# A change to a kernel

A Trainium2 kernel in raw Bass. Each change is traced through the code before it is run; then its result is given, and at the end why.

## The inputs

From the reference program:

~~~python
D_MODEL = 1024
BATCH = 1
SEQ = 1024
DEPTH = 1
CHUNK = 64
HEAD_DIM = 64
A_Q_HEADS = 8
A_KV_HEADS = 2
A_GROUP = A_Q_HEADS // A_KV_HEADS
WINDOW = 128
WIN_CHUNKS = WINDOW // CHUNK
KEY_SPAN = WIN_CHUNKS * CHUNK
B_HEADS = 4
B_V_DIM = 2 * HEAD_DIM
Q_BLOCK = 128
D_FF = 4 * D_MODEL
PLE_DIM = 256
NUM_BUCKETS = 32
MAX_DISTANCE = 128
N_BIAS_HEADS = A_Q_HEADS + B_HEADS
A_Q_W = A_Q_HEADS * HEAD_DIM
A_KV_W = A_KV_HEADS * HEAD_DIM
B_QK_W = B_HEADS * 2 * HEAD_DIM
B_V_W = B_HEADS * B_V_DIM
IN_W = A_Q_W + 2 * A_KV_W + 2 * B_QK_W + B_V_W
MIX_W = A_Q_W + B_V_W
EPS = 1e-6
kernel_name = "hybrid_swa_sink_diffattn_block"
_drawn_inputs = setup_inputs
def setup_inputs(seed: int = 0) -> dict:
    key = jax.random.key(seed)
    ks = jax.random.split(key, 20)
    f32 = jnp.float32
    nrm = lambda k, shape, s: jax.random.normal(k, shape, f32) * s
    gain = lambda k, shape: 1.0 + 0.05 * jax.random.normal(k, shape, f32)
    return {
        "x": nrm(ks[0], (BATCH, SEQ, D_MODEL), 1.0),
        "p": nrm(ks[1], (DEPTH, BATCH, SEQ, PLE_DIM), 1.0),
        "attn_norm_g": gain(ks[2], (DEPTH, D_MODEL)),
        "w_in": nrm(ks[3], (DEPTH, D_MODEL, IN_W), D_MODEL ** -0.5),
        "rel_bias": nrm(ks[4], (NUM_BUCKETS, N_BIAS_HEADS), 0.5),
        "sinks": nrm(ks[5], (DEPTH, A_Q_HEADS), 1.0),
        "lam_q1": nrm(ks[6], (DEPTH, HEAD_DIM), 0.1),
        "lam_k1": nrm(ks[7], (DEPTH, HEAD_DIM), 0.1),
        "lam_q2": nrm(ks[8], (DEPTH, HEAD_DIM), 0.1),
        "lam_k2": nrm(ks[9], (DEPTH, HEAD_DIM), 0.1),
        "subln_g": gain(ks[10], (DEPTH, B_V_DIM)),
        "w_out": nrm(ks[11], (DEPTH, MIX_W, D_MODEL), MIX_W ** -0.5),
        "mlp_norm_g": gain(ks[12], (DEPTH, D_MODEL)),
        "w_up": nrm(ks[13], (DEPTH, D_MODEL, D_FF), D_MODEL ** -0.5),
        "w_down": nrm(ks[14], (DEPTH, D_FF, D_MODEL), D_FF ** -0.5),
        "ple_norm_g": gain(ks[15], (DEPTH, D_MODEL)),
        "w_ple_gate": nrm(ks[16], (DEPTH, D_MODEL, D_MODEL), D_MODEL ** -0.5),
        "w_ple_proj": nrm(ks[17], (DEPTH, PLE_DIM, D_MODEL), PLE_DIM ** -0.5),
        "final_norm_g": gain(ks[18], (D_MODEL,)),
    }
def setup_inputs(seed=0):
    import zlib
    import numpy as np
    out = dict(_drawn_inputs(seed))
    spreads = {}
    factors = {'sinks': 8.0, 'lam_q1': 104.816, 'lam_k2': 101.248, 'ple_norm_g': 23.09, 'lam_k1': 2.943}
    for name, (base, spread) in spreads.items():
        noise = np.random.default_rng([zlib.crc32(name.encode()), seed]).standard_normal(out[name].shape)
        drawn = base * np.exp(spread * noise) if base else spread * noise
        out[name] = __import__('jax').numpy.asarray(drawn.astype(out[name].dtype))
    for name, factor in factors.items():
        out[name] = (out[name] * factor).astype(out[name].dtype)
    return out
~~~

## The kernel

This version passes the check below. Parts that the changes do not touch are left out, as marked.

~~~python
from contextlib import ExitStack
import numpy as np
import concourse.bass as bass
from concourse import mybir
ALU = mybir.AluOpType
ACT = mybir.ActivationFunctionType
F32 = mybir.dt.float32
F32R = mybir.dt.float32r
AX_X = mybir.AxisListType.X
P = 128
T = 1024
D = 1024
DT = D // P
TT = T // P
# ... lines 15 to 36 left out
B11, T1, T2, B22, T3, T4, B21 = range(7)
UP = (B11, T1, T2, B21, T3, B22, T4)
STREAMED = (B11, T1, B21, B22, T4)
# ... lines 40 to 95 left out
def build(nc, x, p, attn_norm_g, w_in, rel_bias, sinks, lam_q1, lam_k1, lam_q2, lam_k2, subln_g, w_out,
          mlp_norm_g, w_up, w_down, ple_norm_g, w_gate, w_ple, final_norm_g, onehot, out):
    ctx = ExitStack()
    with ctx:
# ... lines 100 to 106 left out
        def sem(name):
            return ctx.enter_context(nc.semaphore(name))
# ... lines 109 to 188 left out
        ps = ctx.enter_context(nc.psum_tensor("ps", [P, 8 * 512], F32))
        def bank(b, n=1):
            return ps[:, 512 * b:512 * (b + n)]
# ... lines 192 to 233 left out
        stat = sem("stat")
        mean_ok, pow_ok = sem("mean_ok"), sem("pow_ok")
        diag_ok, rs_ps, rstd_ok = sem("diag_ok"), sem("rs_ps"), sem("rstd_ok")
# ... lines 237 to 244 left out
        b_rd, b_c, b_a = sem("b_rd"), sem("b_c"), sem("b_a")
        b_t, b_at = sem("b_t"), sem("b_at")
        b_o, b_oc, b_sq = sem("b_o"), sem("b_oc"), sem("b_sq")
        b_mean, b_rt, b_on = sem("b_mean"), sem("b_rt"), sem("b_on")
        sp_hi, sp_lo = sem("sp_hi"), sem("sp_lo")
        a_s, a_r, a_k, a_n, a_m = sem("a_s"), sem("a_r"), sem("a_k"), sem("a_n"), sem("a_m")
        a_e, a_d, a_rd, a_nr = sem("a_e"), sem("a_d"), sem("a_rd"), sem("a_nr")
        a_t, a_at, a_o = sem("a_t"), sem("a_at"), sem("a_o")
        a_hi, a_lo = sem("a_hi"), sem("a_lo")
        h_back, h_back2 = sem("h_back"), sem("h_back2")
        act_hi, act_ok = sem("act_hi"), sem("act_ok")
        sq_t, sq_ok = sem("sq_t"), sem("sq_ok")
        z_pos, z_sq = sem("z_pos"), sem("z_sq")
        t_ok, s_dve, s_pool = sem("t_ok"), sem("s_dve"), sem("s_pool")
        op_hi, op_lo = sem("op_hi"), sem("op_lo")
        p_done, dn_free = sem("p_done"), sem("dn_free")
        raw_x_full = [sem("raw_x_full0"), sem("raw_x_full1")]
        up_copied, up_third, up_sum = sem("up_copied"), sem("up_third"), sem("up_sum")
        b11_hi, b21_hi, b12_ok, b22_hi = sem("b11_hi"), sem("b21_hi"), sem("b12_ok"), sem("b22_hi")
        sums_raw, sums_hi, sums_ready = sem("sums_raw"), sem("sums_hi"), sem("sums_ready")
        b11_lo, t_lo, b21_lo, b22_lo = sem("b11_lo"), sem("t_lo"), sem("b21_lo"), sem("b22_lo")
        lo_saved = [sem(f"lo_saved{n}") for n in range(len(STREAMED))]
        lo_in = [sem("lo_in0"), sem("lo_in1")]
        ple_in, ple_tr, ple_hi_ok, ple_lo_ok = sem("ple_in"), sem("ple_tr"), sem("ple_hi_ok"), sem("ple_lo_ok")
        pw_full = [sem("pw_full0"), sem("pw_full1")]
        pw_hi, pw_lo = sem("pw_hi"), sem("pw_lo")
        ple_done, gt_r, gt_s, gt_m = sem("ple_done"), sem("gt_r"), sem("gt_s"), sem("gt_m")
        h_gain = sem("h_gain")
        y_tr, y_act, y_dve = sem("y_tr"), sem("y_act"), sem("y_dve")
        half_mm, h_last, sq_last = sem("half_mm"), sem("h_last"), sem("sq_last")
        part_ok = sem("part_ok")
        y_out_sp, y_out_act = sem("y_out_sp"), sem("y_out_act")
        block = ctx.enter_context(nc.Block())
        def half_of(r):
            return slice(r * HALF, (r + 1) * HALF)
        def u_tokens(u, t, j0=0, j1=DT):
            return u[t // 4][:, j0 * HALF:j1 * HALF].rearrange("p (j t) -> p j t", t=HALF)[
                :, :, t % 4 * P:(t % 4 + 1) * P]
        def done(name, half):
            return JOB_DONE[name, half]
        def wait_taken(engine, name, half):
            engine.wait_ge(job_free[JOB_BANK[name, half]], JOB_TURN[name, half] + 1)
        def block_end(b):
            for h_ in range(B_HEADS):
                for name, first in ((f"V{h_}", v_block(h_)), (f"K{h_}", k_block(h_)), (f"Q{h_}", q_block(h_))):
                    if b == first:
                        return JOB_DONE[name, 1]
            for r in range(2):
                if b == KA_BLOCK[r]:
                    return JOB_DONE["AK", r]
                if b == VA_BLOCK[r]:
                    return JOB_DONE["AV", r]
                if 0 <= b - QA_BLOCK[r] < 4:
                    return JOB_DONE[f"AQ{b - QA_BLOCK[r]}", r]
            if b >= OUT1:
                return JOB_DONE[f"O{OUT_ORDER[b - OUT1]}", 1]
            return JOB_DONE[f"O{b - OUT0}", 0]
        def stage_block(g, n):
            return MLP0 + 7 * g + n
        def up_product(c, n):
            return stage_block(2 * c, n)
        def product(c, n):
            return stage_block(2 * c + 1, n)
        def raw_count(n):
            return 16 * MLP0 + 128 + 32 * (n + 1)
        def a22_slot(g):
            return (g // 2 + g) % 2
        def stream(c, i):
            return 5 * c + i
        def stream_count(m):
            return 16 * sum(k % 2 == m % 2 for k in range(4, m + 1))
        def up_hi_at(x):
            return (B11, B21, B22, T4, T1, T2, T3).index(x) * 2 * T
        def up_lo_at(c, x):
            if x in STREAMED:
                return stream(c, STREAMED.index(x)) % 2 * 2 * T
            return {T2: 2, T3: 3}[x] * 2 * T
        def down_bank(c, n, i):
            a, b, third, d = pairs_of(c)
            pair = ((a, d), (third, b))[n % 2][i // 2]
# ... lines 325 to 331 stand in the diff
        def kview(w):
            return w.rearrange("(k p) n -> p k n", p=P)
        win_v, wout_v, wgate_v = kview(w_in), kview(w_out), kview(w_gate)
        wup_v, wdown_v, wple_v = kview(w_up), kview(w_down), kview(w_ple)
        wout_a = w_out.rearrange("(k p) n -> p k n", p=HD)
        @block.sync
        def _(sp):
            def raw(s):
                return w_raw[:, s * D:(s + 1) * D].rearrange("p (k m) -> p k m", m=P)
            def load(b, s, src, wait=True):
                if wait:
                    sp.wait_ge(lo_done, b - 1)
                for k in range(0, DT, 4):
                    sp.dma_start(raw(s)[:, k:k + 4, :], src[:, k:k + 4, :]).then_inc(raw_full[s], 16)
            def load_in(b, col, wait=True):
                load(b, b % 2, win_v[:, :, col:col + P], wait)
            def load_v(hh):
                load_in(v_block(hh), 1792 + hh * P, wait=hh > 0)
            def load_k(hh):
                load_in(k_block(hh), 1280 + hh * P, wait=hh > 0)
            def load_q(hh):
                load_in(q_block(hh), 768 + hh * P)
            def load_aq(j, r):
                b = QA_BLOCK[r] + j
                sp.wait_ge(lo_done, b - 1)
                for g in range(2):
                    c = (4 * g + j) * HD
                    sp.dma_start(raw(b % 2)[:, :, g * HD:(g + 1) * HD], win_v[:, :, c:c + HD]
                                 ).then_inc(raw_full[b % 2], 16)
            def load_out(j, r, b=None):
                b = OUT0 + j if r == 0 else b
                cols = slice(j * P, (j + 1) * P)
                sp.wait_ge(lo_done, b - 1)
                sp.dma_start(raw(b % 2)[:, 4:8, :], wout_v[:, 4:8, cols]).then_inc(raw_full[b % 2], 16)
                for g in range(2):
                    sp.dma_start(raw(b % 2)[g * HD:(g + 1) * HD, 0:4, :], wout_a[:, 4 * g:4 * g + 4, cols]
                                 ).then_inc(raw_full[b % 2], 16)
            for t in range(TT):
                sp.dma_start(x_raw[:, t * D:(t + 1) * D], x[0, t * P:(t + 1) * P, :]).then_inc(x_in[t], 16)
                if t == 0:
                    for i, g in enumerate((attn_norm_g[0], mlp_norm_g[0], ple_norm_g[0], final_norm_g)):
                        sp.dma_start(g_rows[8 * i:8 * i + 8, :], g.rearrange("(j q) -> j q", q=P)).then_inc(g_in, 16)
                    sp.dma_start(g_rows[32:33, :], subln_g[0].rearrange("(j q) -> j q", j=1)).then_inc(g_in, 16)
                if t == 2:
                    load_v(0)
                if t == 3:
                    load_k(0)
            for c in range(4):
                h0 = 4 * (c % 2) + 2 * (c // 2)
                sp.dma_start(sink[:, 2 * c:2 * c + 2], sinks[0, h0:h0 + 2].partition_broadcast(P)).then_inc(misc_in, 16)
            for i, l in enumerate((lam_q1, lam_k1, lam_q2, lam_k2)):
                sp.dma_start(lam_in[:, i * HD:(i + 1) * HD], l[0].partition_broadcast(P)).then_inc(misc_in, 16)
            def read_band(i, dst, read):
                band = line_rows[i * P * LINE:(i + 1) * P * LINE - P].rearrange("(q l) -> q l", l=LINE - 1)
                sp.dma_start(dst, band[:, P - 1:P - 1 + 256]).then_inc(read, 16)
            sp.wait_ge(ln_sb, 2)
            sp.dma_start(line_once[0:A_HEADS, :], lines[0:A_HEADS, 0:LINE]).then_inc(ln_out, 16)
            sp.dma_start(line_once[A_HEADS:12, :], lines[A_HEADS:12, LINE:2 * LINE]).then_inc(ln_out, 16)
            sp.wait_ge(ln_out, 32)
            sp.dma_start(line_rows.rearrange("(i q l) -> i q l", q=P, l=LINE),
                         line_once.unsqueeze(1).to_broadcast([12, P, LINE])).then_inc(ln_rows, 16)
            load_q(0)
            load_v(1)
            sp.wait_ge(ln_rows, 16)
            sp.wait_ge(lam_p, 1)
            for i in range(B_HEADS):
                read_band(A_HEADS + i, bias_b[:, i * 256:(i + 1) * 256], bias_b_in)
            sp.wait_ge(x_h, TT)
            sp.dma_start(h_save, x_t[:, :]).then_inc(h_saved, 16)
            load_k(1)
            load_q(1)
            sp.wait_ge(x_lo, TT // 2)
            for i in range(A_HEADS):
                c = a_place(i) * 256
                read_band(i, bias_a[:, c:c + 256], bias_a_in)
            load_v(2)
            load_k(2)
            load_q(2)
            load_v(3)
            load_k(3)
# ... lines 412 to 451 left out
            for i, j in enumerate(OUT_ORDER):
                load_out(j, 1, OUT1 + i)
                if i == 4:
                    sp.wait_ge(b11_lo, 4)
# ... lines 456 to 460 left out
            sp.wait_ge(t_lo, 13)
            save_lo(1, up_lo[:, 2 * T:4 * T])
            sp.wait_ge(t_lo, 16)
            save_lo(4, t4_lo[:, :])
            sp.wait_ge(b21_lo, 4)
            save_lo(2, up_lo[:, 0:2 * T])
            for c in range(CHUNKS):
# ... lines 468 to 479 left out
                else:
                    sp.wait_ge(b22_lo, 4)
# ... lines 482 to 548 left out
        def _(pool):
# ... lines 550 to 657 left out
            def clear_acc(stats):
                pool.wait_ge(stat, stats)
# ... lines 660 to 726 left out
        def _(act):
# ... lines 728 to 743 left out
            def take_rstd(n, bank_):
                act.wait_ge(rs_ps, n)
                nc.scalar.copy(rstd[:, :], bank(bank_, 2)).then_inc(rstd_ok, 1)
# ... lines 747 to 775 left out
            def exp_b(u, t):
# ... lines 777 to 779 left out
                nc.scalar.activation(e_at(k, t)[:, 0:n], ps[:, s0:s0 + n], ACT.Exp, bias=nmax[:, m:m + 1],
                                     accum_out=den_t[:, m:m + 1]).then_inc(b_e, 1)
            def evac_b(u):
# ... lines 783 to 785 left out
                nc.scalar.copy(at_at(k)[:, 0:n], ps[:, s0:s0 + n]).then_inc(b_at, 1)
            def take_b(u):
# ... lines 788 to 792 left out
                nc.scalar.activation(o, ps[:, o0:o0 + P], ACT.Copy, scale=rden[:, r:r + 1]).then_inc(b_oc, 1)
                act.wait_ge(b_oc, u + 1)
                nc.scalar.activation(o_sq[:, :], o, ACT.Square, accum_out=ssq_b[:, c:c + 1]).then_inc(b_sq, 1)
            def exp_a(v):
                s, c0 = v % 2, first_key(v)
                act.wait_ge(a_m, v + 1)
                for m in range(4):
                    c = m * 256
                    nc.scalar.activation(e_a[s][:, c + c0:c + 256], ps[:, s_a(v) + c + c0:s_a(v) + c + 256], ACT.Exp,
# ... lines 802 to 804 left out
            def evac_a(v):
                c0 = HALF if v < 2 else 0
                act.wait_ge(a_t, v + 1)
                nc.scalar.copy(at_a[v % 2][:, c0:T], ps[:, s_a(v) + c0:s_a(v) + T]).then_inc(a_at, 1)
            def a_tiles(u, v):
                return u_tokens(u, v // 2, 2 * (v % 2), 2 * (v % 2) + 2)
            def hi_a(v):
                act.wait_ge(a_o, v + 1)
                nc.scalar.copy(a_tiles(u_hi, v), ps[:, s_a(v):s_a(v) + 256].rearrange("p (j t) -> p j t", t=P)
# ... lines 814 to 888 left out
            def t_piece(i, n):
                x = T_ORDER[n]
                o = up_hi_at(x) + i * HALF
                act.wait_ge(sums_raw, 4 * i + (n + 1 if x != T2 else 4))
                nc.scalar.copy(up_hi[:, o:o + HALF], bank(T_BANK[x])).then_inc(sums_hi, 1)
# ... lines 894 to 908 left out
            for n, j in enumerate(OUT_ORDER):
# ... lines 910 to 921 left out
                if n % 2 == 0:
                    if j >= 2:
                        act.wait_ge(sums_raw, 4 * (j - 2) + 4)
                        act.wait_ge(t_lo, 4 * (j - 1))
# ... lines 926 to 943 left out
            def round_down(c, n, ready, count):
# ... lines 945 to 949 left out
                else:
                    raw = block_raw[RAW[(B11, T1, T2, B22, T3, T4, B21)[n]]][:, :]
# ... lines 952 to 960 left out
            def copy_third(c):
                _, _, third, _ = pairs_of(c)
                act.wait_ge(blk_done, up_product(c, 1) + 1 - DONE0)
                nc.scalar.copy(block_raw[RAW[T4]][:, :], bank(2 * third, 2)).then_inc(up_third, 1)
# ... lines 965 to 1011 left out
            round_block(block_lo[RAW[T1]], r21[:, :], z_sq, 4 * CHUNKS)
# ... lines 1013 to 1078 left out
        def _(pe):
# ... lines 1080 to 1138 left out
            nc.tensor.transpose(ps[:, 7 * 512:7 * 512 + 33], g_rows[0:33, :], ident[0:33, 0:33]).then_inc(g_tr, 1)
# ... lines 1140 to 1152 left out
            for i in range(2):
                pe.wait_ge(x_h, 3 + i)
                nc.tensor.matmul(ps[0:12, (1 + 2 * i) * 512:(1 + 2 * i) * 512 + LINE], relb[:, :],
# ... lines 1156 to 1175 left out
            pe.wait_ge(rstd_ok, 1)
            for half in range(2):
                project("Q0", half, q_block(0), range(DT))
            def score_b(u):
# ... lines 1180 to 1186 left out
                for c in range(0, n, HALF):
                    w = min(HALF, n - c)
                    for t in range(2):
                        rows, s0 = slice(t * HD, (t + 1) * HD), s_at(k, t) + c
                        mm = nc.tensor.matmul(ps[:, s0:s0 + w], q_b[hh % 2][rows, ORDER[k] * P:(ORDER[k] + 1) * P],
# ... lines 1192 to 1194 left out
            def trans_b(u):
                k = u % TT
                pe.wait_ge(b_a, u + 1)
                for n in range(ORDER[k] + 1):
                    o = s_at(k, 0) + n * P
                    mm = nc.tensor.transpose(ps[:, o:o + P], e_at(k, 0)[:, n * P:(n + 1) * P], ident[:, :])
                mm.then_inc(b_t, 1)
            def pv_b(u):
# ... lines 1203 to 1208 left out
                for n in range(ORDER[k] + 1):
                    mm = nc.tensor.matmul(ps[:, o:o + P], at_at(k)[:, n * P:(n + 1) * P],
# ... lines 1211 to 1221 left out
            def score_a(v):
# ... lines 1223 to 1237 left out
                for jj in range(2):
                    for g in range(2):
                        rows, c = slice(g * HD, (g + 1) * HD), s_a(v) + g * HALF + jj * 256
                        mm = nc.tensor.matmul(ps[:, c + c0:c + 256], aq[2 * s + jj][rows, i * P:(i + 1) * P],
                                              ak[rows, (i - 1) * P + c0:(i + 1) * P], start=True, stop=True)
                mm.then_inc(a_s, 1)
            def trans_a(v):
# ... lines 1245 to 1247 left out
                for kt in range(0 if v >= 2 else 1, 2):
                    for m in range(4):
                        o = s_a(v) + kt * HALF + m * P
                        e = e_a[v % 2][:, m * 256 + kt * P:m * 256 + (kt + 1) * P]
                        mm = nc.tensor.transpose(ps[:, o:o + P], e, ident[:, :])
                mm.then_inc(a_t, 1)
            def pv_a(v):
# ... lines 1255 to 1259 left out
                for kt in range(kt0, 2):
                    for g in range(2):
                        c = (i - 1 + kt) * P + g * HD
                        mm = nc.tensor.matmul(ps[g * HD:(g + 1) * HD, s_a(v):s_a(v) + 256], av[:, c:c + HD],
# ... lines 1264 to 1281 left out
                if hh in (1, 2) and p == 14:
                    turn_o(hh - 1, 0)
                if hh in (1, 2) and p == 18:
                    turn_o(hh - 1, 1)
                if hh == 3 and p == 6:
                    turn_av(0)
                if hh == 3 and p == 10:
                    turn_o(2, 0)
                if hh == 3 and p == 14:
                    turn_o(2, 1)
                name, half, b = job_in(hh, p // 4)
                project(name, half, b, range(2 * (p % 4), 2 * (p % 4) + 2))
            def step_b(hh, k):
                u = TT * hh + k
                trans_b(u)
                part_b(hh, 3 * k)
                pv_b(u)
                part_b(hh, 3 * k + 1)
                if u + 2 < N_UNIT:
                    score_b(u + 2)
                else:
                    score_a(u + 2 - N_UNIT)
                part_b(hh, 3 * k + 2)
            BEHIND = (4, 5, 6, 7, 0, 1, 2, 3)
            def part_a(q):
                if q == 2:
                    turn_av(1)
                if q == 8:
                    turn_o(3, 0)
                if q == 11:
                    turn_o(3, 1)
                if q < 12:
                    for n in a_share(q):
                        project(f"AQ{n // DT}", 1, QA_BLOCK[1] + n // DT, [n % DT])
                    return
                for n in o_share(q - 12):
                    j, step = o_step(n)
                    if (j, step) == (0, 0):
                        pe.wait_ge(sp_lo, 4)
                    if (j, step) == (0, 4):
                        pe.wait_ge(a_lo, 8)
                    project(f"O{j}", 0, OUT0 + j, [step], BEHIND)
            def step_a(v):
                trans_a(v)
                if v < N_SLOT - 2:
                    score_a(v + 2)
                part_a(2 * v)
                pv_a(v)
                part_a(2 * v + 1)
            pe.wait_ge(first_ok, 1)
            for half in range(2):
                turn("VT0", half, v_raw)
            pe.wait_ge(first_ok, 2)
            for u in range(2):
                score_b(u)
            for half in range(2):
                project("V1", half, v_block(1), range(DT))
            for hh in range(B_HEADS):
                for k in range(TT):
                    step_b(hh, k)
            for v in range(N_SLOT):
                step_a(v)
            pe.wait_ge(sp_lo, 8)
            for i, j in enumerate(OUT_ORDER):
                for n in range(DT):
                    if (i, n) == (0, 4):
                        pe.wait_ge(a_lo, N_SLOT)
                    project(f"O{j}", 1, OUT1 + i, [n], BEHIND)
            def sums(n, bank_, squares, missing=0):
                pe.wait_ge(sq_ok, (DT + 1) * n + DT - missing)
                for t in range(TT):
                    o = bank_ * 512 + t
                    mm = nc.tensor.matmul(ps[:, o:o + 1], squares[:, t * P:(t + 1) * P], ones[:, 0:1], start=True,
                                          stop=True)
                mm.then_inc(stat, 1)
            def step(o, w0, s, xh, xl, first, last, onto=False):
                wh, wl = w_hi[:, s * D + w0:s * D + w0 + P], w_lo[:, s * D + w0:s * D + w0 + P]
                for m, (w, xx) in enumerate(((wh, xh), (wh, xl), (wl, xh))):
                    mm = nc.tensor.matmul(o, w, xx, start=(first and m == 0), stop=(last and m == 2),
                                          skip_group_check=onto)
                return mm
            def lo_ready(c, n):
                x = UP[n]
                if c == 0 and n == 0:
                    pe.wait_ge(sums_raw, 10)
                if x not in STREAMED:
                    if c == 0:
                        pe.wait_ge(t_lo, 16)
                    return
                i = STREAMED.index(x)
                m = stream(c, i)
# ... lines 1373 to 1379 stand in the diff
                o = (b if c == 0 else a, third, b, a, b, d, b)[n]
                s = up_product(c, n) % 2
                pe.wait_ge(lo_done, up_product(c, n) + 1)
                lo_ready(c, n)
                if n < 2 and c:
                    pe.wait_ge(dn_free, 32 * (c - 1) + (26, 28)[n])
                if n in (2, 3):
                    pe.wait_ge(up_copied, c + 1)
                if n in (4, 5):
                    pe.wait_ge(up_sum, 2 * c + 1)
# ... lines 1390 to 1395 stand in the diff
                        mm = step(bank(2 * o + i), k * 256 + i * P, s, xh, xl, n < 2 and k == 0, k == 3, n >= 2)
                if 1 in tiles:
                    mm.then_inc(blk_done, 1)
            def products(c, n):
                b = product(c, n)
                x = (B11, T1, T2, B22, T3, T4, B21)[n]
                xh, xl = block_hi[n % 3], block_lo[RAW[x] if n else B11_LO]
                pe.wait_ge(lo_done, b + 1)
                pe.wait_ge(op_lo, 7 * c + n + 1)
                for i in range(4):
                    if n < 2 and i in (0, 2):
                        if (n, i) == (0, 2):
                            pe.wait_ge(op_lo, 7 * c + 2)
                        elif (n, i) == (1, 0):
                            pe.wait_ge(t_ok, 4 * c + 4)
                        else:
                            pe.wait_ge(z_pos, 4 * c + (1, 4)[n])
                    elif n in (2, 3, 4, 5):
                        pe.wait_ge(dn_free, 32 * c + 4 * (n - 2) + i + 1)
                    elif n == 6:
                        pe.wait_ge(dn_free, 32 * c + 16 + 2 * i + 2)
                    for kk in range(2):
                        mm = step(down_bank(c, n, i), kk * HALF + i * P, b % 2, xh[:, half_of(kk)], xl[:, half_of(kk)],
                                  n in (0, 1, 5, 6) and kk == 0, kk == 1, n in (2, 3, 4))
                    mm.then_inc(p_done if i < 3 else blk_done, 1)
            def last_tile(e, row, halves, kks=range(2)):
                b = product(CHUNKS - 1, e // 2)
                hi = ((block_hi[0], block_hi[2]), (block_lo[RAW[T1]], block_hi[1]))[row]
                lo = ((block_lo[B11_LO], block_lo[B12_RAW]), (block_lo[RAW[B21]], block_lo[RAW[B22]]))[row]
                for half in halves:
                    for kk in kks:
                        k = 2 * row + kk
                        mm = step(bank(2 * (e % 4) + half), k * 2 * P + e % 2 * P, b % 2, hi[half][:, half_of(kk)],
                                  lo[half][:, half_of(kk)], k == 0, k == 3)
                return mm
            for c in range(CHUNKS):
                for n in range(7):
                    if (c, n) == (0, 2):
                        pe.wait_ge(t_lo, 16)
                        sums(1, 5, acc_mlp)
                    if (c, n) == (0, 3):
                        up_products(c, n, range(1))
                        spread(2, 4)
                        up_products(c, n, range(1, 2))
                    else:
                        up_products(c, n)
                if c < CHUNKS - 1:
                    for n in range(7):
                        products(c, n)
            pe.wait_ge(lo_done, product(CHUNKS - 1, 0) + 1)
            pe.wait_ge(op_lo, LAST + 3)
            for e in range(2):
                pe.wait_ge(z_pos, 4 * (CHUNKS - 1) + 1 + e)
                last_tile(e, 0, range(2))
                last_tile(e, 1, range(1, 2))
            pe.wait_ge(op_lo, LAST + 4)
            for e in range(2):
                last_tile(e, 1, range(1)).then_inc(blk_done if e else p_done, 1)
            for e in range(2, DT):
                if e % 2 == 0:
                    pe.wait_ge(lo_done, product(CHUNKS - 1, e // 2) + 1)
                if e < 4:
                    pe.wait_ge(z_pos, 4 * (CHUNKS - 1) + 1 + e)
                else:
                    pe.wait_ge(ps_free, e - 3)
                last_tile(e, 0, range(2))
                last_tile(e, 1, range(2)).then_inc(blk_done if e % 2 else p_done, 1)
            def ple(j, s, free=True):
                pe.wait_ge(pw_lo, j + 1)
                if free:
                    pe.wait_ge(ps_free, DT + j - 1)
                for k in range(2):
                    w0 = 2 * T + (2 * s + k) * P
                    mm = passes(ple_hi[:, w0:w0 + P], ple_lo[:, w0:w0 + P], ple_hi, ple_lo, k, 4 + 2 * s, k == 0, k == 1)
                mm.then_inc(ple_done, 1)
            def turn_ple(k):
                for t in range(TT):
                    o = (4 + 2 * k) * 512 + t * P
                    mm = nc.tensor.transpose(ps[:, o:o + P], p_raw[:, t * PLE + k * P:t * PLE + (k + 1) * P],
                                             ident[:, :])
                mm.then_inc(ple_tr, 1)
            def turn_second():
                pe.wait_ge(rstd_ok, 3)
# ... lines 1479 to 1496 left out
            def turn_y(t, js):
                o = (0, 4, 2)[t % 3] * 512
                pe.wait_ge(h_gain, DT + t // 4)
                for j in js:
                    src = h[:, j * T + t * P:j * T + (t + 1) * P] if j < DT - 1 else temp[0][:, t * P:(t + 1) * P]
                    mm = nc.tensor.transpose(ps[:, o + j * P:o + (j + 1) * P], src, ident[:, :])
# ... lines 1503 to 1511 left out
            def last_sums(r):
                pe.wait_ge(sq_last, r + 1)
                for t in range(4 * r, 4 * r + 4):
                    mm = nc.tensor.matmul(ps[:, 6 * 512 + TT + t:6 * 512 + TT + t + 1], sqt[:, t * P:(t + 1) * P],
                                          ones[:, 0:1], start=True, stop=True)
                mm.then_inc(stat, 1)
# ... lines 1518 to 1533 left out
        def _(dve):
            dve.wait_ge(g_tr, 1)
            nc.vector.tensor_copy(g_col[:, 0:33], ps[:, 7 * 512:7 * 512 + 33]).then_inc(g_ok, 1)
            dve.wait_ge(g_ok, 1)
            nc.vector.tensor_scalar(gb[:, :], g_col[:, 32:33], 1.0 - LAM_INIT, None, ALU.mult).then_inc(vch, 1)
            for t in range(TT + 1):
# ... lines 1540 to 1558 left out
                if t == 4:
                    for i in range(2):
                        dve.wait_ge(ln_ps, i + 1)
                        nc.vector.tensor_copy(lines[:, i * LINE:(i + 1) * LINE],
                                              ps[0:12, (1 + 2 * i) * 512:(1 + 2 * i) * 512 + LINE]).then_inc(ln_sb, 1)
# ... lines 1564 to 1570 left out
            def mean_square(n, sums_):
                nc.vector.tensor_scalar(mean[:, :], sums_, 1.0 / D, EPS, ALU.mult, ALU.add).then_inc(mean_ok, 1)
            def diagonals(n):
                dve.wait_ge(pow_ok, n)
                nc.vector.tensor_tensor(diag[:, :].rearrange("p (t q) -> p t q", q=P),
                                        ident[:, :].unsqueeze(1).to_broadcast([P, TT, P]),
                                        rs8[:, :].unsqueeze(2).to_broadcast([P, TT, P]), ALU.mult).then_inc(diag_ok, 1)
            dve.wait_ge(x_ss, TT)
            mean_square(1, ssq[:, :])
            diagonals(1)
            dve.wait_ge(rstd_ok, 1)
# ... lines 1582 to 1600 left out
            def soft_b(u, t):
# ... lines 1602 to 1604 left out
                near = ps[:, s0 + n - w:s0 + n]
# ... lines 1606 to 1608 left out
                nc.vector.tensor_reduce(nmax[:, m:m + 1], ps[:, s0:s0 + n], AX_X, ALU.max, negate=True).then_inc(b_m, 1)
# ... lines 1610 to 1632 left out
            def soft_a(v):
                s, c0 = v % 2, first_key(v)
                sc = ps[:, s_a(v):s_a(v) + T].rearrange("p (m k) -> p m k", k=256)[:, :, c0:]
# ... lines 1636 to 1655 left out
            def lo_a(v):
# ... lines 1657 to 1659 left out
                nc.vector.tensor_tensor(lo, ps[:, s_a(v):s_a(v) + 256].rearrange("p (j t) -> p j t", t=P),
# ... lines 1661 to 1777 left out
                                               in1=z_hi[:, bass.ds(j * T, T)].bitcast(F32), op0=ALU.mult,
                                               op1=ALU.subtract).then_inc(act_ok, 1)
            def token_norm(n, bank_):
                dve.wait_ge(stat, n - 1)
                mean_square(n, ps[:, bank_ * 512:bank_ * 512 + TT])
                diagonals(n)
                dve.wait_ge(rstd_ok, n)
            def gained_rest(x, i, j, half, out_at, hi_ok, n, out_ok):
                o = up_hi_at(x) + i * HALF
                dve.wait_ge(hi_ok, n)
                nc.vector.scalar_tensor_tensor(out=up_lo[:, out_at:out_at + HALF],
                                               in0=h[:, j * T + half * HALF:j * T + (half + 1) * HALF],
                                               scalar=g_col[:, 8 + j:9 + j], in1=up_hi[:, o:o + HALF].bitcast(F32),
                                               op0=ALU.mult, op1=ALU.subtract).then_inc(out_ok, 1)
            def token_sum(i, n):
                x = T_ORDER[n]
                out = bank(T_BANK[x])
                g0, g4 = g_col[:, 8 + i:9 + i], g_col[:, 12 + i:13 + i]
                h0 = h[:, i * T:i * T + HALF]
                h40, h41 = h[:, (i + 4) * T:(i + 4) * T + HALF], h[:, (i + 4) * T + HALF:(i + 5) * T]
                if x == T1:
                    in0, g, in1, op = h0, g0, b12_bank(i), ALU.subtract
                    dve.wait_ge(b12_ok, i + 1)
                    if i:
                        dve.wait_ge(sums_raw, 4 * i)
                        dve.wait_ge(t_lo, 4 * i)
                elif x == T3:
                    in0, g, in1, op = h41, g4, b12_bank(i), ALU.subtract
                elif x == T2:
                    in0, g, in1, op = h41, g4, bank(T_BANK[T1]), ALU.add
                else:
                    in0, g, in1, op = h40, g4, bank(T_BANK[T2]), ALU.subtract
                    dve.wait_ge(sums_raw, 4 * i + 3)
                nc.vector.scalar_tensor_tensor(out=out, in0=in0, scalar=g, in1=in1, op0=ALU.mult,
                                               op1=op).then_inc(sums_raw, 1)
            def sum_rest(i, n):
                x = T_ORDER[n]
                o = up_hi_at(x) + i * HALF
                to = (up_lo_at(0, x) if x != T4 else 0) + i * HALF
                dve.wait_ge(sums_raw, 4 * i + n + 1)
                dve.wait_ge(sums_hi, 4 * i + n + 1)
                nc.vector.tensor_tensor((t4_lo if x == T4 else up_lo)[:, to:to + HALF], bank(T_BANK[x]),
                                        up_hi[:, o:o + HALF].bitcast(F32), ALU.subtract).then_inc(t_lo, 1)
            def sum_s1(g):
                x = a22_slot(g)
                dve.wait_ge(raw_full[1], raw_count(g))
                dve.wait_ge(raw_x_full[x], 32 * (g + 1))
                if g:
                    dve.wait_ge(lo_done, stage_block(g - 1, 5 if g % 2 else 3) + 1)
                nc.vector.tensor_tensor(s_sum[:, :], w_raw[:, D:2 * D], raw_x[x][:, :], ALU.add).then_inc(s_dve, 1)
            def sum_s3(g):
                dve.wait_ge(s_pool, 2 * g + 1)
                dve.wait_ge(s_dve, 2 * g + 1)
                nc.vector.tensor_tensor(w_raw[:, D:2 * D], raw_x[a22_slot(g)][:, :], w_raw[:, 0:D],
                                        ALU.subtract).then_inc(s_dve, 1)
            take_out(DT - 1, 0)
            for i in range(4):
                gained_rest(B11, i, i, 0, i * HALF, b11_hi, i + 1, b11_lo)
            dve.wait_ge(h_back2, 32)
            for n, j in enumerate(OUT_ORDER):
                take_out(j, 1)
                wait_taken(dve, f"O{j}", 1)
                if n % 2 == 0:
                    token_sum(j, 0)
                    sum_rest(j, 0)
                    if n == DT - 2:
                        sum_s1(0)
                else:
                    for m in range(1, 4):
                        token_sum(j - 4, m)
                    for m in range(1, 4):
                        sum_rest(j - 4, m)
            def gained_lo(j, g0, n):
                dve.wait_ge(act_hi, n + 1)
                nc.vector.scalar_tensor_tensor(out=z_lo[:, bass.ds(j * T, T)], in0=h[:, bass.ds(j * T, T)],
                                               scalar=g_col[:, bass.ds(g0 + j, 1)],
                                               in1=z_hi[:, bass.ds(j * T, T)].bitcast(F32), op0=ALU.mult,
                                               op1=ALU.subtract).then_inc(act_ok, 1)
            def first_blocks():
                dve.wait_ge(blk_done, up_product(0, 0) + 1 - DONE0)
# ... lines 1858 to 1863 stand in the diff
                    gained_rest(B22, i, i + 4, 1, 2 * T + i * HALF, b22_hi, i + 1, b22_lo)
            def plus_third(c, to, n):
                a, b, third, d = pairs_of(c)
                dve.wait_ge(blk_done, up_product(c, n) + 1 - DONE0)
                dve.wait_ge(up_third, c + 1)
                if c:
                    dve.wait_ge(dn_free, 32 * c)
                nc.vector.tensor_tensor(bank(2 * to, 2), bank(2 * b, 2), block_raw[RAW[T4]][:, :], ALU.subtract
                                        ).then_inc(up_sum, 1)
            def hidden(c, m, pair, half, raw):
                z = bank(2 * pair, 2).rearrange("p (i t) -> p i t", t=HALF)
                to = raw[:, :].rearrange("p (i t) -> p i t", t=HALF)
                r = rstd[:, half_of(half)].unsqueeze(1).to_broadcast([P, 2, HALF])
                nc.vector.scalar_tensor_tensor(out=to, in0=z, scalar=0.0, in1=r, op0=ALU.max,
                                               op1=ALU.mult).then_inc(z_pos, 1)
            def rest(count, lo, raw, hi):
                dve.wait_ge(op_hi, count)
                nc.vector.tensor_tensor(block_lo[lo][:, :], raw, hi[:, :].bitcast(F32), ALU.subtract).then_inc(op_lo, 1)
            def rest_of(c, n):
                _, _, third, d = pairs_of(c)
                x = RAW[(B11, T1, T2, B22, T3, T4, B21)[n]]
                raw = bank(2 * (d if n == 1 else third), 2) if n in (1, 2) else block_raw[x][:, :]
                rest(7 * c + n + 1, B11_LO if n == 0 else x, raw, block_hi[n % 3])
            def block_sum(to, low, high):
                nc.vector.tensor_tensor(to, low, high, ALU.subtract).then_inc(t_ok, 1)
            def gather(c, n):
                d0 = 32 * c + 4 * n if n < 5 else 32 * c + 4 * n + 4
                for i in range(4):
                    if i < 3:
                        dve.wait_ge(p_done, 21 * c + 3 * n + i + 1)
                    else:
                        dve.wait_ge(blk_done, product(c, n) + 1 - DONE0)
                    if n == 3:
                        dve.wait_ge(dn_free, 32 * c + 8 + i + 1)
                    if n == 5:
                        dve.wait_ge(dn_free, 32 * c + 16 + 2 * i + 1)
                    o = down_bank(c, n, i)
                    low, high = h[:, i * T:(i + 1) * T], h[:, (i + 4) * T:(i + 5) * T]
                    if n in (0, 6):
                        to = [low[:, half_of(0)]]
                    elif n in (2, 3):
                        to = [low[:, half_of(1)]]
                    elif n == 1:
                        to = [high[:, half_of(1)]]
                    elif n == 5:
                        to = [high[:, half_of(0)]]
                    else:
                        to = [high[:, half_of(0)], high[:, half_of(1)]]
                    for hq in to:
                        nc.vector.tensor_tensor(hq, o, hq, ALU.add).then_inc(dn_free, 1)
            for c in range(CHUNKS):
                a, b, third, d = pairs_of(c)
                g = 2 * c
                last = c == CHUNKS - 1
# ... lines 1918 to 1924 stand in the diff
                if not last:
                    sum_s1(g + 1)
                rest_of(c, 0)
                dve.wait_ge(up_sum, 2 * c + 1)
                plus_third(c, third, 4)
                dve.wait_ge(up_sum, 2 * c + 2)
                hidden(c, 1, third, 1, r22)
                if last:
                    dve.wait_ge(z_sq, 4 * c + 2)
                    rest(LAST + 2, RAW[B22], r22[:, :], block_hi[1])
                dve.wait_ge(blk_done, up_product(c, 5) + 1 - DONE0)
                hidden(c, 2, d, 1, r12)
                dve.wait_ge(z_sq, 4 * c + 3)
                if last:
                    rest(LAST + 3, B12_RAW, r12[:, :], block_hi[2])
                    dve.wait_ge(blk_done, up_product(c, 6) + 1 - DONE0)
                    hidden(c, 3, b, 0, r21)
                    dve.wait_ge(z_sq, 4 * c + 4)
                    rest(LAST + 4, RAW[B21], r21[:, :], block_lo[RAW[T1]])
                    break
                d2, third2 = bank(2 * d, 2), bank(2 * third, 2)
                block_sum(block_raw[RAW[T3]][:, :], r22[:, :], d2)
                dve.wait_ge(t_ok, 4 * c + 1)
                block_sum(d2, d2, r11[:, :])
                dve.wait_ge(t_ok, 4 * c + 2)
                block_sum(third2, r22[:, :], d2)
                dve.wait_ge(blk_done, up_product(c, 6) + 1 - DONE0)
                hidden(c, 3, b, 0, r21)
                rest_of(c, 1)
                dve.wait_ge(t_ok, 4 * c + 3)
                rest_of(c, 2)
                dve.wait_ge(z_sq, 4 * c + 4)
                block_sum(block_raw[RAW[T4]][:, :], r21[:, :], third2)
                gather(c, 0)
                rest_of(c, 3)
                sum_s3(g + 1)
                gather(c, 1)
                rest_of(c, 4)
                gather(c, 2)
                dve.wait_ge(t_ok, 4 * c + 4)
                rest_of(c, 5)
                gather(c, 3)
                rest_of(c, 6)
                gather(c, 4)
                sum_s1(g + 2)
                gather(c, 5)
                gather(c, 6)
            for e in range(DT):
                residual(e)
                gained_lo(e, 16, e)
            token_norm(3, 6)
            for k in range(2):
                dve.wait_ge(ple_hi_ok, k + 1)
                nc.vector.tensor_tensor(ple_lo[:, k * T:(k + 1) * T], bank(4 + 2 * k, 2),
                                        ple_hi[:, k * T:(k + 1) * T].bitcast(F32), ALU.subtract).then_inc(ple_lo_ok, 1)
            def gate(j, s):
                tj = temp[s][:, :]
                hj = h[:, bass.ds(j * T, T)]
                dve.wait_ge(blk_done, GATE0 - DONE0 + j + 1)
                nc.vector.tensor_tensor(tj, bank(2 * s, 2), rstd[:, :], ALU.mult).then_inc(gt_r, 1)
                dve.wait_ge(gt_s, j + 1)
                dve.wait_ge(ple_done, j + 1)
                nc.vector.tensor_tensor(tj, bank(4 + 2 * s, 2), tj, ALU.mult).then_inc(gt_m, 1)
                dve.wait_ge(gt_m, j + 1)
                nc.vector.tensor_tensor(hj, hj, tj, ALU.add).then_inc(ps_free, 1)
            for j in range(DT - 2):
                gate(j, j % 2)
            gate(DT - 2, 0)
            def last_gate(r):
                c = slice(r * HALF, (r + 1) * HALF)
                dve.wait_ge(half_mm, r + 1)
                nc.vector.tensor_tensor(temp[1][:, half_of(r)], bank(2 + r), rstd[:, c],
                                        ALU.mult).then_inc(gt_r, 1)
            def last_residual(r):
                tj = temp[1][:, half_of(r)]
                hj = h[:, (DT - 1) * T + r * HALF:(DT - 1) * T + (r + 1) * HALF]
                dve.wait_ge(gt_s, DT + r)
                dve.wait_ge(ple_done, DT)
                nc.vector.tensor_tensor(tj, bank(6 + r), tj, ALU.mult).then_inc(gt_m, 1)
                dve.wait_ge(gt_m, DT + r)
# ... lines 2005 to 2008 left out
            def last_mean(r):
                c = slice(4 * r, 4 * r + 4)
                dve.wait_ge(stat, 4 + r)
                nc.vector.scalar_tensor_tensor(out=mean[:, c], in0=ps[:, 6 * 512 + TT + 4 * r:6 * 512 + TT + 4 * r + 4],
# ... lines 2013 to 2021 left out
            dve.wait_ge(stat, 3)
            nc.vector.tensor_scalar(mean_b[:, :], ps[:, 6 * 512:6 * 512 + TT], 1.0 / D, EPS, ALU.mult,
# ... lines 2024 to 2052 left out
~~~

## The check

Each version is built for the chip and then run in the instruction-level simulator with its race detector on. The run must end, and the outputs must be finite and agree with the reference within bounds. A version can fail by a data race, a semaphore race, a deadlock, NaN or inf, wrong values, a read of memory that it has not written, or a refusal by the build. The simulator fills memory that was never written with NaN and refuses most reads of bytes that still belong to an earlier tile.

## Change 1, to the kernel above

~~~diff
--- before.py
+++ after.py
@@ -325,7 +325,7 @@
             return bank(2 * pair + i % 2)
         RAW = {B11: 0, T3: 1, B22: 2, B21: 3, T1: 4, T2: 5, T4: 6}
         B12_RAW, B11_LO = 1, 7
-        T_BANK = {T1: 0, T2: 1, T3: 4, T4: 5}
+        T_BANK = {T1: 0, T3: 1, T2: 4, T4: 5}
         T_ORDER = (T1, T3, T2, T4)
         r11, r12, r22, r21 = (block_raw[n] for n in (RAW[B11], B12_RAW, RAW[B22], RAW[B21]))
         LAST = 7 * (CHUNKS - 1)
@@ -1373,7 +1373,7 @@
                 if m >= 4:
                     pe.wait_ge(lo_in[m % 2], stream_count(m))
                 else:
-                    pe.wait_ge((b11_lo, t_lo, b21_lo, b22_lo)[i], (4, 15, 4, 4)[i])
+                    pe.wait_ge((b11_lo, t_lo, b21_lo, b22_lo)[i], (4, 13, 4, 4)[i])
             def up_products(c, n, tiles=range(2)):
                 a, b, third, d = pairs_of(c)
                 x = UP[n]
@@ -1390,6 +1390,8 @@
                 if n == 6:
                     pe.wait_ge(up_sum, 2 * c + 2)
                 for i in tiles:
+                    if (c, n, i) == (0, 1, 1):
+                        pe.wait_ge(t_lo, 14)
                     for k in range(4):
                         xh = up_hi[:, up_hi_at(x) + k * HALF:up_hi_at(x) + (k + 1) * HALF]
                         xl = up_lo[:, up_lo_at(c, x) + k * HALF:up_lo_at(c, x) + (k + 1) * HALF]
@@ -1858,6 +1860,8 @@
                 dve.wait_ge(lo_saved[0], 16)
                 for i in range(4):
                     gained_rest(B21, i, i + 4, 0, i * HALF, b21_hi, i + 1, b21_lo)
+                dve.wait_ge(stat, 1)
+                mean_square(2, ps[:, 5 * 512:5 * 512 + TT])
                 dve.wait_ge(blk_done, up_product(0, 1) + 1 - DONE0)
                 dve.wait_ge(lo_saved[1], 16)
                 for i in range(4):
@@ -1918,7 +1922,8 @@
                 sum_s3(g)
                 if c == 0:
                     first_blocks()
-                    token_norm(2, 5)
+                    diagonals(2)
+                    dve.wait_ge(rstd_ok, 2)
                 plus_third(c, d, 2)
                 dve.wait_ge(blk_done, up_product(c, 3) + 1 - DONE0)
                 hidden(c, 0, a, 0, r11)
~~~

### Trace

1. The hunks in order.
 - `T_BANK`: T3 moves from PSUM bank 4 to bank 1, T2 from bank 1 to bank 4. T1 stays in 0, T4 in 5. `T_ORDER` is unchanged.
 - `lo_ready`: for c = 0 and x = T1, the `t_lo` wait drops from 15 to 13.
 - `up_products`: a new `pe.wait_ge(t_lo, 14)` before tile i = 1 of (c, n) = (0, 1).
 - `first_blocks`: adds `dve.wait_ge(stat, 1)` and `mean_square(2, ...)`, reading bank 5, writing `mean`, raising `mean_ok`.
 - Chunk loop: `token_norm(2, 5)` becomes `diagonals(2)` and `dve.wait_ge(rstd_ok, 2)`.

2. Does the bank swap break the sums? For token i, T1 writes bank 0, T3 writes bank 1, T2 reads bank 0 and writes bank 4, and T4 reads bank 4 and writes bank 5. T4's `dve.wait_ge(sums_raw, 4 * i + 3)` covers T2's result. T2's read of bank 0 follows `sum_rest(i, 0)`, which waited for `sums_raw` 4i+1. All names go through `T_BANK`, so writers and readers agree.

3. Can ACT and DVE collide after the swap? ACT's `t_piece` reads T3 from bank 1 at `sums_raw` 4i+2, while DVE goes on to banks 0, 4 and 5. For T2 it waits for 4i+4, after T4 has finished reading bank 4. The next token's T1 waits for `t_lo` 4i, so all four rests are over. No collision appears here.

4. Numbers of `t_lo` for the last token, i = 3: T1's rest is 13, T3's 14, T2's 15, T4's 16. The even iteration n = 6 runs `token_sum(3, 0)` and `sum_rest(3, 0)`, giving 13. The odd iteration n = 7 runs `take_out(7, 1)`, then the sums T3, T2, T4 (`sums_raw` 14, 15, 16), and only then the rests 14, 15, 16.

5. Which banks does product (0, 1) write? `o` is `third`, and the tiles go to `bank(2 * o + i)`. `pairs_of` is left out. `sums(1, 5, acc_mlp)` writes bank 5 after this product without waiting for its copy, which excludes pair 2. The old wait for 15 covered T2 in bank 1, and the new wait for 14 before tile 1 covers T3 now in bank 1. Both fit `third` = 0: tile 0 in bank 0, tile 1 in bank 1.

6. Is bank 0 free at `t_lo` 13? T1's own rest has read it. But `in0, g, in1, op = h41, g4, bank(T_BANK[T1]), ALU.add` for T2 of i = 3 reads bank 0 later, at `sums_raw` 15. The value 13 does not cover that read. Under the old value 15 it was covered, since rests 14 to 16 follow all three sums on DVE.

7. Does another printed wait close it? Before tile 0 of n = 1, PE waits for `lo_done` of the block. Its sum comes from `sum_s1(0)`, issued at n = 6, before the T2 sum. Product n = 0 waits for `sums_raw` 10, a count of token i = 2. `up_copied` and `dn_free` do not apply to n = 1, c = 0. The rounding of stage weights is left out, so whether `lo_done` brings an ACT wait for `sums_raw` 16 is not shown. The new wait for 14 sits at i = 1, after tile 0's twelve matmuls. No printed line orders tile 0 behind T2's read of bank 0.

8. What follows? PE writes bank 0 × all quadrants with `start` set while DVE may still have to read T1 there. The Trainium skill's PSUM page says two engines on one bank and quadrant at once raise a collision, and that accesses must be guarded by semaphore. The 24 matmuls of product 0 make a late PE likely, but elapsed time is no ordering.

9. Is tile 1 sound? At `t_lo` 14 T3's rest has read bank 1, and `sums_hi` 14 was awaited by that rest. The operand T1 hi and lo needs 13 only. This place closes.

10. Can the early `stat` wait hang? PE raises `stat` in `sums(1, 5, ...)` after product 1 and needs `t_lo` 16, which DVE delivered before the chunk loop. Product 1 needs S1, summed at n = 6. DVE's next wait was for product 1 anyway. No cycle appears in the printed lines.

11. Is `mean_square(2)` safe? Bank 5 gets its sums before `stat` 1, and products 2 and 3 stay off pair 2. `spread(2, 4)` depends on the diagonals, hence on `mean`. The old `mean` was consumed before `rstd_ok` 1. `diagonals(2)` keeps its `pow_ok` wait, and `plus_third` still follows `rstd_ok` 2.

12. Weighing: the moved mean and the swap hold. The lowered count leaves the T2 sum's read of bank 0 against the first tile of product (0, 1) with no printed order. The remaining doubt is the unseen rounding path. The forecast is a data race on PSUM bank 0.

Verdict before the run: it fails with a data race (chance of passing: 27 in 100).

### Result

The version failed with a data race.

~~~text
PsumBankConflict: PSUM bank conflict (core 0): PE WRITE(ps) and the earlier DVE READ(ps) both use PSUM bank 0, partitions 0-31, and nothing orders them: the earlier instruction is DVE instruction #475 and engine PE is only synchronized with DVE instructions through #472.
Prior Instruction I-9911 : DVE TensorScalarPtr out=[dt.float32@ps_set+2048:[[4096, 128], [1, 512]]] in=[dt.float32@h_71_set+7680:[[8192, 128], [1, 512]], dt.float32@g_col_137_set+15:[[33, 128], [1, 1]], dt.float32@ps_set:[[4096, 128], [1, 512]]] op0=AluOpType.mult reverse0=False op1=AluOpType.add reverse1=False apply_transpose=False is_tensor_scalar_addr=False is_scalar_tensor_tensor=True is_tensor_tensor_scan=False negate_second_output=False  update:S[sums_raw]++1
Current Instruction I-5116 :  PE Matmult wait:S[t_lo]>=13 out=[dt.float32@ps_set:[[4096, 128], [1, 512]]] in=[dt.float32r@up_hi_107_set+8192:[[14336, 128], [1, 512]], dt.float32r@w_hi_124_set+1024:[[2048, 128], [1, 128]]] start_tensor_calc=True stop_tensor_calc=False tile_size=(128, 128) tile_position=(0, 0) 
~~~

## Trying a fix

Step 6 found it: DVE #475, reading `ps_set` and writing at +2048 (bank 4), is T2's sum, `sums_raw` 15; PE reaches DVE only through #472. Tile 0 must also await `sums_raw` 15; restoring `t_lo` 15 would add a rest that bank 0 does not need.

~~~diff
--- before.py
+++ after.py
@@ -1382,4 +1382,6 @@
                 pe.wait_ge(lo_done, up_product(c, n) + 1)
                 lo_ready(c, n)
+                if (c, n) == (0, 1):
+                    pe.wait_ge(sums_raw, 15)
                 if n < 2 and c:
                     pe.wait_ge(dn_free, 32 * (c - 1) + (26, 28)[n])
~~~

`sums_raw` 15 is raised by T2's sum for i = 3, the last read of bank 0, so tile 0 follows it; `t_lo` 14 still guards bank 1. All `sums_raw` increments come from DVE in order, and that sum waits for nothing from product (0, 1), so neither a semaphore race nor a deadlock appears. What remains is a fault hidden so far, in the earlier mean or the swapped banks, where some lines are left out. Chance of passing: 88 in 100.

The patched version passed the check.

The run confirms that the wait for `sums_raw` 15 cures the fault on bank 0 in the simulator; the patched version was not run on a chip. Tile 0 no longer overlaps `take_out(7, 1)` and the sums of T3 and T2 on DVE. The message gives #472 as PE's reach into DVE, without tying it to `t_lo` 13. Restoring 15 would add T4's sum and two rests, T3's and T2's, not "a rest". No run tested the early mean alone.

## Why change 1 failed

The deciding rule comes from the Trainium skill's PSUM page: two engines on one bank and quadrant must be ordered by a semaphore. Before the change `t_lo` 15 gave that order, because the rests of iteration n = 7 follow its three sums on DVE.

On a chip an actual overlap would raise `PSUM_COLLISION` and give the reader wrong data, or an early PE write would replace T1. Whether the timing meets is not run.

The trace in hindsight. The forecast was right, and steps 6 and 7 decided it. Step 5 inferred `third` = 0 with `pairs_of` left out; the matmul's write to bank 0 confirms it. Step 7 left open whether `lo_done` brought cover through the unseen rounding; the message settles that it did not. Step 11's "products 2 and 3 stay off pair 2" also rested on left-out lines. The patched version keeps the bank swap, the 13, the wait for 14 and the early mean, and it passes, so the doubt that steps 10 and 11 left to unprinted lines is settled in the simulator.

To carry over. When a wait count that guards a PSUM bank is lowered, list every remaining access by another engine to the bank and quadrants about to be overwritten, including later sums that take the old value as an operand, and check that the new count or another wait puts the overwrite behind all of them.
